# A change to a kernel

A Trainium2 kernel in raw Bass. Each change is traced through the code before it is run; then its result is given, and at the end why.

## The inputs

From the reference program:

~~~python
D_MODEL = 2048
BATCH = 1
SEQ = 256
DEPTH = 2
N_A = (DEPTH + 1) // 2
N_B = DEPTH - N_A
D_RNN = D_MODEL
LRU_BLOCK = 256
N_BLK = D_RNN // LRU_BLOCK
CONV_W = 4
LRU_C = 8.0
N_HEADS = D_MODEL // 128
NOPE_D = 128
ROPE_D = 64
QK_D = NOPE_D + ROPE_D
V_D = 128
Q_LORA = 512
KV_LORA = 512
ROPE_THETA = 10000.0
Q_BLOCK = 128
D_FF = ((8 * D_MODEL // 3 + 255) // 256) * 256
NORM_EPS = 1e-6
kernel_name = "yoco_rglru_mla_hybrid"
_drawn_inputs = setup_inputs
def setup_inputs(seed: int = 0) -> dict:
    key = jax.random.key(seed)
    ks = jax.random.split(key, 32)
    f32 = jnp.float32
    def w(k, shape, fan_in):
        return jax.random.normal(k, shape, f32) * (fan_in ** -0.5)
    def gain(k, shape):
        return 1.0 + 0.02 * jax.random.normal(k, shape, f32)
    def bias(k, shape):
        return 0.02 * jax.random.normal(k, shape, f32)
    x = jax.random.normal(ks[0], (BATCH, SEQ, D_MODEL), f32)
    offset = jax.random.randint(ks[1], (BATCH, 1), 0, 1024, dtype=jnp.int32)
    positions = offset + jnp.arange(SEQ, dtype=jnp.int32)[None, :]
    u = jax.random.uniform(ks[2], (N_A, D_RNN), f32, minval=0.9, maxval=0.999)
    a0 = u ** (1.0 / LRU_C)
    lru_lambda = jnp.log(a0) - jnp.log1p(-a0)
    return {
        "x": x,
        "positions": positions,
        "norm_mix": gain(ks[3], (DEPTH, D_MODEL)),
        "norm_ffn": gain(ks[4], (DEPTH, D_MODEL)),
        "lru_w_in": w(ks[5], (N_A, D_MODEL, 2 * D_RNN), D_MODEL),
        "lru_b_in": bias(ks[6], (N_A, 2 * D_RNN)),
        "lru_conv_w": w(ks[7], (N_A, CONV_W, D_RNN), CONV_W),
        "lru_conv_b": bias(ks[8], (N_A, D_RNN)),
        "lru_w_gate": w(ks[9], (N_A, N_BLK, LRU_BLOCK, 2 * LRU_BLOCK), LRU_BLOCK),
        "lru_b_gate": bias(ks[10], (N_A, N_BLK, 2 * LRU_BLOCK)),
        "lru_lambda": lru_lambda,
        "lru_w_out": w(ks[11], (N_A, D_RNN, D_MODEL), D_RNN),
        "lru_b_out": bias(ks[12], (N_A, D_MODEL)),
        "kv_norm_in": gain(ks[13], (D_MODEL,)),
        "w_dkv": w(ks[14], (D_MODEL, KV_LORA + ROPE_D), D_MODEL),
        "kv_latent_norm": gain(ks[15], (KV_LORA,)),
        "w_ukv": w(ks[16], (KV_LORA, N_HEADS, NOPE_D + V_D), KV_LORA),
        "k_norm": gain(ks[17], (QK_D,)),
        "w_dq": w(ks[18], (N_B, D_MODEL, Q_LORA), D_MODEL),
        "q_latent_norm": gain(ks[19], (N_B, Q_LORA)),
        "w_uq": w(ks[20], (N_B, Q_LORA, N_HEADS, QK_D), Q_LORA),
        "q_norm": gain(ks[21], (N_B, QK_D)),
        "w_o": w(ks[22], (N_B, N_HEADS * V_D, D_MODEL), N_HEADS * V_D),
        "ffn_w_in": w(ks[23], (DEPTH, D_MODEL, 2 * D_FF), D_MODEL),
        "ffn_w_out": w(ks[24], (DEPTH, D_FF, D_MODEL), D_FF),
    }
def setup_inputs(seed=0):
    import zlib
    import numpy as np
    out = dict(_drawn_inputs(seed))
    spreads = {}
    factors = {'norm_mix': 4.633,
     'norm_ffn': 2.833,
     'lru_b_gate': 8.0,
     'kv_norm_in': 8.0,
     'kv_latent_norm': 8.0,
     'k_norm': 8.0,
     'q_latent_norm': 8.0,
     'q_norm': 8.0,
     'lru_b_out': 2.974}
    for name, (base, spread) in spreads.items():
        noise = np.random.default_rng([zlib.crc32(name.encode()), seed]).standard_normal(out[name].shape)
        drawn = base * np.exp(spread * noise) if base else spread * noise
        out[name] = __import__('jax').numpy.asarray(drawn.astype(out[name].dtype))
    for name, factor in factors.items():
        out[name] = (out[name] * factor).astype(out[name].dtype)
    return out
~~~

## The kernel

This version passes the check below. Parts that the changes do not touch are left out, as marked.

~~~python
from contextlib import ExitStack
import numpy as np
import concourse.bass as bass
from concourse import mybir
F32 = mybir.dt.float32
F32R = mybir.dt.float32r
I32 = mybir.dt.int32
ALU = mybir.AluOpType
ACT = mybir.ActivationFunctionType
AX = mybir.AxisListType
P = 128
SEQ = 256
NT = SEQ // P
D = 2048
KT = D // P
FF = 5632
W = 512
KC = 4
FB = FF // W
NB = D // W
HEADS, NOPE, ROPE, QK, VD = 16, 128, 64, 192, 128
PAIRS = HEADS // 2
KV_LORA = Q_LORA = 512
DKV = KV_LORA + ROPE
# ... lines 25 to 32 left out
C_LOUT = C_GEL + 16
# ... lines 34 to 37 left out
C_PAIR = C_DQ + 4
C_WO = C_PAIR + 2 * PAIRS
# ... lines 40 to 42 left out
DOWN_C = (C_LOUT, C_DOWN0, C_WO, C_DOWN1)
DOWN_G = (4, FB, 4, FB)
DOWN_G0 = (0, 4, 4 + FB, 8 + FB)
HI0 = {"x": 0, "lru": 16, 0: 80, 1: 96, "mix": 112, 2: 128}
LO0 = {"x": 0, 0: 16, 1: 32, "mix": 48, 2: 64}
G_MIX0, G_FFN0, G_KV, G_MIX1, G_FFN1, G_CKV, G_CQ, G_KN, G_QN = 0, 16, 32, 48, 64, 80, 84, 88, 89
ROWS_A = 90
B_IN, CONV_W, CONV_B = 0, 32, 96
# ... lines 51 to 56 stand in the diff
TWO_PI += (float(2 * np.pi - sum(TWO_PI)),)
PI_DOWN = 3.1415925
def build_program(nc, a, out):
    x, positions = a["x"], a["positions"]
    ctx = ExitStack()
    with ctx:
        def sb(name, shape, dt=F32, stack=ctx):
            return stack.enter_context(nc.sbuf_tensor(name, shape, dt))
        def sem(name):
            return ctx.enter_context(nc.semaphore(name))
# ... lines 67 to 75 stand in the diff
        mask = sb("mask", [P, 3 * P])
        cols = sb("cols", [P, 3, P])
# ... lines 78 to 82 left out
        with nc.sbuf_tensor("feat", [P, 4 * FB, SEQ], F32) as feat:
# ... lines 84 to 102 left out
        with ExitStack() as over:
# ... lines 104 to 110 left out
            posf = sb("posf", [P, NT], F32, over)
            sp = sb("sp", [P, 6, KT], F32, over)
# ... lines 113 to 118 stand in the diff
        gi = gtmp[:, :, :].rearrange("p t w -> p (t w)").rearrange("p (a b) -> p a b", a=4)
        probs = utmp[:, :, :].rearrange("p a b -> p (a b)")[:, 0:2 * 3 * P].rearrange("p (e k) -> p e k", e=2)
        sq = gtmp[:, :, :].rearrange("p t w -> p (t w)")[:, 0:NT * 2 * QK].rearrange("p (t e d) -> p t e d", t=NT, e=2)
        junk = utmp[:, :, :].rearrange("p a b -> p (a b)")[:, 0:2 * W].rearrange("p (t w) -> p t w", t=NT)
        ps = [ctx.enter_context(nc.psum_tensor(f"bank{i}", [P, W], F32)) for i in range(8)]
        SS_X, SS_D, SS_T, RS = 0, 2, 10, 12
# ... lines 125 to 133 left out
        raw_in = [sem(f"raw_in{s}") for s in range(4)]
        w_hi_done = sem("w_hi_done")
        w_lo_done = sem("w_lo_done")
        chunk_used = sem("chunk_used")
# ... lines 138 to 152 left out
        rstd_done = sem("rstd_done")
        ms_done = sem("ms_done")
        act_hi_done = sem("act_hi_done")
        act_lo_done = sem("act_lo_done")
# ... lines 157 to 182 left out
        h_sq = sem("h_sq")
        silu_done = sem("silu_done")
# ... lines 185 to 191 stand in the diff
        c_rstd = sem("c_rstd")
        c_norm = sem("c_norm")
# ... lines 194 to 245 left out
        VEC_A, VEC_ALL, ROPE_ALL = 16 * 9, 16 * len(vec_loads), 16 * len(rope_in_loads)
        @block.sync
# ... lines 248 to 257 stand in the diff
            for s in range(4):
                load(0, s, tile_rows(w_in, s * KC * P, D))
            for dst, src in vec_loads[9:]:
                sp_.dma_start(dst, src, allow_slow_non_contiguous=True).then_inc(vec_bc_in, 16)
# ... lines 262 to 265 left out
            for s in range(4):
                load(C_GATE // 4, s, tile_rows(gate_rows, s * KC * P, 0))
            with sp_.Fori(0, NB) as j:
                for s in range(4):
# ... lines 270 to 290 stand in the diff
            w_ukv = a["w_ukv"].rearrange("c h d -> c (h d)")
            w_uq = a["w_uq"][0].rearrange("c h d -> c (h d)")
# ... lines 293 to 299 stand in the diff
            up(a["ffn_w_in"][1], C_UP1)
            down(a["ffn_w_out"][1], C_DOWN1, FB)
            out_v = out[0].rearrange("(t p) d -> p t d", p=P)
            for b in range(NB):
                sp_.wait_ge(h_done, 3 * NB + b + 1)
                sp_.dma_start(out_v[:, :, b * W:(b + 1) * W], h[:, :, b * W:(b + 1) * W]).then_inc(stored, 16)
            sp_.wait_ge(stored, 16 * NB)
        def col(row_tile, c):
            return cols[:, row_tile, c:c + 1]
        def stat(c, n=1):
            return stats[:, c:c + n]
        gain = {"x": G_MIX0, 0: G_FFN0, 1: G_KV, "mix": G_MIX1, 2: G_FFN1}
        def hT_psum(b, q):
            return ps[2 * b + q // 2][:, (q % 2) * SEQ:(q % 2 + 1) * SEQ]
# ... lines 314 to 331 left out
        def gate_block_done(eng, n):
            if n % 2:
                eng.wait_ge(chunk_used, C_GATE + n // 2 + 1)
            else:
                eng.wait_ge(gate_half, n // 2 + 1)
        def source_ready(eng, d, g):
            if d == 0:
                eng.wait_ge(y_done, g + 1)
            elif d == 2:
                eng.wait_ge(o_done, 2 * g + 2)
# ... lines 342 to 354 stand in the diff
            def split(m, s, of_pair=False):
                if isinstance(m, int) and 4 * m + s >= CHUNKS:
                    return
                size = chunk_size(4 * m + s if isinstance(m, int) else s + (C_PAIR if of_pair else 0))
                act.wait_ge(raw_in[s], 16 * m + 16)
                if not (isinstance(m, int) and m == 0):
                    act.wait_ge(chunk_used, 4 * m + s - 3)
                A.activation(flat_chunk(w_hi, s, size), flat_chunk(raw, s, size), ACT.Copy).then_inc(w_hi_done, 1)
            def act_tiles(kind, b):
                if kind != "x":
                    act.wait_ge(hT_mm, kind * NB + b + 1)
                for q in range(4):
                    k = 4 * b + q
                    if kind == "x":
# ... lines 369 to 374 stand in the diff
            def squares(d, b):
# ... lines 376 to 382 left out
            def stationary(d, g, slot):
                source_ready(act, d, g)
                if not isinstance(g, int) or g >= 4:
                    act.wait_ge(chunk_used, 4 * g + (DOWN_C[d] - 4))
                elif d == 2:
                    act.wait_ge(chunk_used, DOWN_C[d] - (g == 0))
# ... lines 389 to 403 stand in the diff
                            squares(d, b)
                            if b >= 1:
                                act_tiles(d, b - 1)
                        split(g + (DOWN_C[d] // 4 + 1), b)
                if DOWN_G[d] > 4:
                    group(0, act_slot(1))
                    group(1, act_slot(2))
                    with act.Fori(0, (DOWN_G[d] - 3) // 2) as i:
                        for u in range(2):
                            group(2 * i + (2 + u), act_slot(3 + u))
                else:
                    for g in range(DOWN_G[d] - 1):
# ... lines 416 to 441 stand in the diff
            act.wait_ge(x_in[1], 16)
# ... lines 443 to 449 stand in the diff
                A.activation(act_hi[:, k, :], xT_psum(0, k), ACT.Copy,
                             scale=col(0, gain["x"] + k)).then_inc(act_hi_done, 1)
# ... lines 452 to 592 left out
            def pair(m, u, live=True, mid=True, old=True, first=False, last=False):
# ... lines 594 to 616 left out
                if mid:
                    act.wait_ge(t_mm, p)
                    A.activation(knT[:, :, :].rearrange("p e s -> p (e s)"), ps[4][:, :], ACT.Copy, scale=col(0, G_KN))
                    A.activation(qnT[:, :, :].rearrange("p e s -> p (e s)"), ps[5][:, :], ACT.Copy,
                                 scale=col(0, G_QN)).then_inc(t_act, 1)
# ... lines 622 to 655 left out
            down(3)
# ... lines 657 to 668 stand in the diff
                                              in1=act_hi[:, k, :].bitcast(F32), op0=ALU.mult, op1=ALU.subtract)
            def act_tiles(kind, b):
                for q in range(4):
                    k = 4 * b + q
                    if kind == "x":
                        dve.wait_ge(act_hi_done, k + 1)
                    elif q % 2 == 0:
# ... lines 676 to 681 stand in the diff
                dve.wait_ge(chunk_used, DOWN_C[d] + 4 * (DOWN_G[d] - 1) + b + 1)
# ... lines 683 to 688 left out
            def stationary(g, slot, n):
# ... lines 690 to 704 stand in the diff
                            update(d, b)
                            if d < 3 and b >= 1:
                                act_tiles(d, b - 1)
                        split(g + (DOWN_C[d] // 4 + 1), b)
                if DOWN_G[d] > 4:
                    group(0, act_slot(1))
                    group(1, act_slot(2))
                    with dve.Fori(0, (DOWN_G[d] - 3) // 2) as i:
# ... lines 713 to 718 left out
                if d < 3:
                    dve.wait_ge(h_sq, NB * (d + 1))
                    if d:
                        dve.wait_ge(rstd_done, d)
# ... lines 723 to 748 stand in the diff
                n_prep[0] += 1
# ... lines 750 to 752 left out
            V.tensor_tensor_reduce(xn[:, 0, :], h[:, 0, :], h[:, 0, :], 1.0, 0.0, ALU.mult, ALU.add,
                                   stat(SS_X)).then_inc(x_sq[0], 1)
# ... lines 755 to 765 left out
            def columns(r, n_rows):
                dve.wait_ge(cols_mm, r + 1)
                V.tensor_copy(cols[:, r, 0:n_rows], ps[3 + r][:, 0:n_rows]).then_inc(cols_done, 1)
            dve.wait_ge(ident_done, 1)
            dve.wait_ge(x_rstd, 1)
            V.tensor_scalar(diag[:, 0, :], ident[:, :], stat(RS), None, ALU.mult).then_inc(x_diag, 1)
            columns(0, ROWS_A)
            V.tensor_scalar(xn[:, 0, W:D], h[:, 0, W:D], stat(RS), None, ALU.mult).then_inc(xn_dve, 1)
            dve.wait_ge(x_rstd, 2)
            V.tensor_scalar(diag[:, 1, :], ident[:, :], stat(RS + 1), None, ALU.mult).then_inc(x_diag, 1)
            def first_split(kk):
                if kk < KC - 1:
# ... lines 778 to 784 stand in the diff
                lo_tile(k, xT_psum(0, k), col(0, gain["x"] + k)).then_inc(act_lo_done, 1)
# ... lines 786 to 801 left out
            def convolve(j):
                for w in (3, 2, 1, 0):
                    for q in range(4):
                        k = 4 * j + q
                        tap = col(1, CONV_W + KT * w + k)
                        src, dst = utmp[:, q, w:w + SEQ], feat[:, k, :]
# ... lines 808 to 817 left out
            for n in range(C_REC, C_GATE):
# ... lines 819 to 827 left out
                if n == 5:
                    dve.wait_ge(lam_exp, 1)
                    y, s1, s2, q1 = sp[:, 1, :], sp[:, 3, :], sp[:, 4, :], sp[:, 5, :]
# ... lines 831 to 1096 left out
        def _(pe):
            T = nc.tensor
            def products(outs, k, t_of, s, kk, c0, width, first, last):
                for t in range(NT):
                    hi, lo = (buf[:, k, t * P:(t + 1) * P] for buf in (act_hi, act_lo))
                    passes = ((hi, w_hi), (hi, w_lo), (lo, w_hi))
                    for n, (x_part, w_part) in enumerate(passes):
                        wp = t_of(w_part, s, kk)[:, c0:c0 + width]
# ... lines 1105 to 1111 stand in the diff
                    if kk == at and between:
                        between()
                    i = products(outs, k0 + kk, rows_of, s, kk, 0, width, first and kk == 0, last and kk == KC - 1)
                i.then_inc(chunk_used, 1)
            def transpose_h(d, b):
                pe.wait_ge(h_done, d * NB + b + 1)
                for q in range(4):
                    for t in range(NT):
# ... lines 1120 to 1138 stand in the diff
                        pe.wait_ge(q_norm, PAIRS)
                    elif d == 2 and b == 2:
# ... lines 1141 to 1157 stand in the diff
                    with pe.Fori(0, (DOWN_G[d] - 3) // 2) as i:
                        for u in range(2):
                            group(2 * i + (2 + u), act_slot(2 + u))
                else:
# ... lines 1162 to 1193 stand in the diff
            def transpose_x(b):
                if b == 0:
                    pe.wait_ge(x_diag, 2)
                else:
                    pe.wait_ge(act_lo_done, 4 * b)
# ... lines 1199 to 1212 left out
            transpose_x(0)
            def lru_tiles(idx, s, kks, move, first, last):
# ... lines 1215 to 1221 stand in the diff
                return i
            def in_tiles(idx, s, kks):
                return lru_tiles(idx, s, kks, lambda kk: (act_hi[:, 4 * s + kk, :], act_lo[:, 4 * s + kk, :]),
                                 s == 0 and kks[0] == 0, s == 3 and kks[-1] == 3)
            def in_block(idx, m):
                for s in range(4):
                    pe.wait_ge(w_lo_done, 4 * m + s + 1)
                    in_tiles(idx, s, range(4)).then_inc(chunk_used, 1)
# ... lines 1230 to 1395 left out
    result = run_bass_kernel_spmd(nc, [feeds], core_ids=[0])
    return result.results[0]["out"]
~~~

## The check

Each version is built for the chip and then run in the instruction-level simulator with its race detector on. The run must end, and the outputs must be finite and agree with the reference within bounds. A version can fail by a data race, a semaphore race, a deadlock, NaN or inf, wrong values, a read of memory that it has not written, or a refusal by the build. The simulator fills memory that was never written with NaN and refuses most reads of bytes that still belong to an earlier tile.

## Change 1, to the kernel above

~~~diff
--- before.py
+++ after.py
@@ -51,6 +51,12 @@
 ROWS_B = 112
 B_GATE, LAM = 0, 32
 ROWS_C = 48
+LO_TILES = 18
+LO_AT = (0, 10, 6, 14)
+SIDE_AT = 12
+S_UNITS = (2, 4, 6)
+FIRST_ORDER = (2, 0, 1, 3)
+S_BLOCKS = FB - 1
 def act_slot(g):
     return 4 * g if g < 2 else 8 + 4 * (g % 2)
 TWO_PI = (6.28125, float(np.floor((2 * np.pi - 6.28125) * 2 ** 20) / 2 ** 20))
@@ -67,9 +73,19 @@
         h = sb("h", [P, NT, D])
         act_hi = sb("act_hi", [P, KT, SEQ], F32R)
         act_lo = sb("act_lo", [P, KT, SEQ], F32R)
-        raw = sb("raw", [P, 4, KC, W])
-        w_hi = sb("w_hi", [P, 4, KC, W], F32R)
-        w_lo = sb("w_lo", [P, 4, KC, W], F32R)
+        with nc.sbuf_tensor("raw", [P, 4, KC, W], F32) as raw_t:
+            pass
+        raw_lo_t = sb("raw_lo", [P, 4, KC, W], F32R)
+        w_hi_t = sb("w_hi", [P, 4, KC, W], F32R)
+        with nc.sbuf_tensor("t_raw", [P, LO_TILES, W], F32) as t_raw:
+            pass
+        w_lo_t = sb("w_lo", [P, LO_TILES, W], F32R)
+        raw, raw_lo, w_hi = ([t[:, s, :, :] for s in range(4)] for t in (raw_t, raw_lo_t, w_hi_t))
+        w_lo = [w_lo_t[:, LO_AT[s]:LO_AT[s] + KC, :] for s in range(4)]
+        def side_tiles(t, r):
+            return t[:, SIDE_AT + 3 * r:SIDE_AT + 3 * r + 3, :].rearrange("p a n -> p (a n)").rearrange(
+                "p (j r c) -> p j r c", j=3, r=4)
+        s_hi, s_lo = side_tiles(w_lo_t, 0), side_tiles(w_lo_t, 1)
         gtmp = sb("gtmp", [P, NT, W])
         utmp = sb("utmp", [P, 4, 260])
         ident = sb("ident", [P, P])
@@ -113,6 +129,9 @@
             diag = sb("diag", [P, NT, P], F32, over)
         feat = sb("feat_all", [P, 4 * FB, SEQ])
         flat = feat[:, :, :].rearrange("p a b -> p (a b)")
+        side_a = feat[:, 32:38, :].rearrange("p (j k) s -> p j k s", j=3)
+        side = feat[:, 38:44, :].rearrange("p a s -> p (a s)").rearrange("p (j r c) -> p j r c", j=3, r=4)
+        mix = utmp[:, :, :].rearrange("p a b -> p (a b)")[:, 0:2 * W].rearrange("p (t w) -> p t w", t=NT)
         xn = flat[:, 0:NT * D].rearrange("p (t d) -> p t d", t=NT)
         ckr = flat[:, 0:NT * DKV].rearrange("p (t d) -> p t d", t=NT)
         cq = flat[:, 5 * SEQ:5 * SEQ + NT * Q_LORA].rearrange("p (t d) -> p t d", t=NT)
@@ -185,7 +204,18 @@
         g_done = sem("g_done")
         gT_mm = sem("gT_mm")
         gT_act = sem("gT_act")
-        gT_dve = sem("gT_dve")
+        side_copied = sem("side_copied")
+        side_done = sem("side_done")
+        u_side = sem("u_side")
+        side_hi = sem("side_hi")
+        side_lo = sem("side_lo")
+        t_sum = sem("t_sum")
+        sum_hi = sem("sum_hi")
+        p1_done = sem("p1_done")
+        u_step = sem("u_step")
+        u_done = sem("u_done")
+        c_gate = sem("c_gate")
+        r_done = sem("r_done")
         ckr_done = sem("ckr_done")
         c_sq = sem("c_sq")
         cq_sq = sem("cq_sq")
@@ -248,10 +278,10 @@
         def _(sp_):
             for t in range(NT):
                 sp_.dma_start(h[:, t, :], x[0, t * P:(t + 1) * P, :]).then_inc(x_in[t], 16)
-            def load(m, s, src, dst=None):
+            def load(m, s, src, dst=None, in_place=False):
                 if not (isinstance(m, int) and m == 0):
-                    sp_.wait_ge(w_lo_done, 4 * m + s - 3)
-                sp_.dma_start(raw[:, s, :, :] if dst is None else dst, src).then_inc(raw_in[s], 16)
+                    sp_.wait_ge(chunk_used if in_place else w_lo_done, 4 * m + s - 3)
+                sp_.dma_start(raw[s] if dst is None else dst, src).then_inc(raw_in[s], 16)
             def tile_rows(w, r, c, width=W):
                 return w[r:r + KC * P, :].rearrange("(k p) n -> p k n", p=P)[:, :, bass.ds(c, width)]
             w_in = a["lru_w_in"][0]
@@ -270,21 +300,29 @@
                     load(j + C_GEL // 4, s, tile_rows(w_in, s * KC * P, j * W))
             def down(w, c0, groups):
                 by_group = w.rearrange("(g k p) n -> p g k n", k=KC, p=P)
-                with sp_.Fori(0, groups) as g:
+                if groups == FB:
+                    for n, b in enumerate(FIRST_ORDER):
+                        load(c0 // 4, n, by_group[:, 0, :, b * W:(b + 1) * W], in_place=True)
+                with sp_.Fori(int(groups == FB), groups) as g:
                     for b in range(NB):
                         src = by_group[:, bass.ds(g, 1), :, b * W:(b + 1) * W]
                         load(g + c0 // 4, b, src.rearrange("p g k n -> p (g k) n"))
             def up(w, c0):
-                with sp_.Fori(0, FB) as i:
-                    for c in range(8):
-                        col = i * W + (c // 4) * FF
-                        load(2 * i + (c0 // 4 + c // 4), c % 4, tile_rows(w, (c % 4) * KC * P, col))
+                by_half = w.rearrange("(k p) (f n) -> p f k n", p=P, f=2)
+                def unit(i, u, at, in_place):
+                    load(2 * i + ((c0 + u) // 4), u % 4, by_half[:, :, 2 * u:2 * u + 2, at],
+                         raw[u % 4].rearrange("p (f k) n -> p f k n", f=2), in_place)
+                for u in range(8):
+                    unit(0, u, slice(0, W), u >= 4)
+                with sp_.Fori(1, FB) as i:
+                    for u in range(8):
+                        unit(i, u, bass.ds(i * W, W), True)
             down(a["lru_w_out"][0], C_LOUT, 4)
             up(a["ffn_w_in"][0], C_UP0)
             down(a["ffn_w_out"][0], C_DOWN0, FB)
             for j in range(8):
                 src = a["w_dkv"][2 * j * P:(2 * j + 2) * P, :].rearrange("(k p) n -> p k n", p=P)
-                dst = raw[:, j % 4, :, :].rearrange("p k n -> p (k n)")[:, 0:2 * DKV]
+                dst = raw[j % 4].rearrange("p k n -> p (k n)")[:, 0:2 * DKV]
                 load((C_DKV + j) // 4, j % 4, src, dst.rearrange("p (k n) -> p k n", k=2))
             for s in range(4):
                 load(C_DQ // 4, s, tile_rows(a["w_dq"][0], s * KC * P, 0))
@@ -293,7 +331,7 @@
             with sp_.Fori(0, PAIRS // 2) as i:
                 for u in range(2):
                     load(i + C_PAIR // 4, 2 * u, tile_rows(w_ukv, 0, i * (2 * W) + u * W))
-                    dst = raw[:, 2 * u + 1, :, :].rearrange("p k n -> p (k n)")[:, 0:KC * 2 * QK]
+                    dst = raw[2 * u + 1].rearrange("p k n -> p (k n)")[:, 0:KC * 2 * QK]
                     load(i + C_PAIR // 4, 2 * u + 1, tile_rows(w_uq, 0, i * (4 * QK) + u * 2 * QK, 2 * QK),
                          dst.rearrange("p (k n) -> p k n", k=KC))
             down(a["w_o"][0], C_WO, 4)
@@ -342,13 +380,22 @@
             else:
                 f0 = FB * (d // 2)
                 eng.wait_ge(gT_act, g + (f0 + 1))
-                eng.wait_ge(gT_dve, g + (f0 + 1))
         def chunk_size(n):
             if C_DKV <= n < C_DQ:
                 return 2 * DKV
             return KC * 2 * QK if C_PAIR <= n < C_WO and n % 2 else KC * W
         def flat_chunk(buf, s, size):
-            return buf[:, s, :, :].rearrange("p k n -> p (k n)")[:, 0:size]
+            return buf[s].rearrange("p k n -> p (k n)")[:, 0:size]
+        def is_sum(i, u):
+            return u in S_UNITS and not (isinstance(i, int) and i in (0, FB))
+        def unit_no(f, i, u):
+            return 3 * i + (3 * (S_BLOCKS * f - 1) + S_UNITS.index(u))
+        def banks_of(odd):
+            return (ps[4:8], ps[0:4]) if odd else (ps[0:4], ps[4:8])
+        def sum_tiles(t, s):
+            return t[:, LO_AT[s]:LO_AT[s] + 3, :]
+        def sum_hi_tiles(s):
+            return w_lo_t[:, LO_AT[s] + 3:LO_AT[s] + 6, :]
         @block.scalar
         def _(act):
             A = nc.scalar
@@ -369,6 +416,11 @@
                         act.wait_ge(xT_mm, k + 1)
                     A.activation(act_hi[:, k, :], xT_psum(b, q) if kind == "x" else hT_psum(b, q), ACT.Copy,
                                  scale=col(0, gain[kind] + k)).then_inc(act_hi_done, 1)
+                    if kind in (0, 2) and b and q == 1:
+                        for n in range(2):
+                            i = A.activation(side_a[:, b - 1, n, :], hT_psum(b, n), ACT.Copy,
+                                             scale=col(0, gain[kind] + 4 * b + n))
+                        i.then_inc(side_copied, 1)
                     if kind == 1 and q % 2:
                         A.activation(feat[:, k - 1:k + 1, :].rearrange("p a b -> p (a b)"), ps[2 * b + q // 2][:, :],
                                      ACT.Copy).then_inc(hT_copied, 1)
@@ -389,15 +441,28 @@
                 else:
                     act.wait_ge(chunk_used, DOWN_C[d] - 3 + g)
                 A.activation(act_hi[:, slot:slot + 4, :], feat[:, bass.ds(4 * g, 4), :], ACT.Copy).then_inc(st_hi, 1)
-            def gT_out(i, n):
+            def gT_out(i, n, banks):
                 act.wait_ge(gT_mm, n)
-                A.activation(feat[:, bass.ds(4 * i, 2), :], ps[4][:, :].rearrange("p (a b) -> p a b", a=2),
-                             ACT.Copy).then_inc(gT_act, 1)
+                for a, bank in enumerate(banks):
+                    e = A.activation(feat[:, bass.ds(4 * i + 2 * a, 2), :],
+                                     bank[:, :].rearrange("p (a b) -> p a b", a=2), ACT.Copy)
+                e.then_inc(gT_act, 1)
+            def split_sums(m, s, q):
+                act.wait_ge(raw_in[s], 16 * m + 16)
+                act.wait_ge(chunk_used, 4 * m + s - 3)
+                A.activation(w_hi[s][:, 0:2, :], raw[s][:, 0:2, :], ACT.Copy)
+                A.activation(w_hi[s][:, 3, :], raw[s][:, 3, :], ACT.Copy)
+                act.wait_ge(t_sum, 3 * q + 1)
+                A.activation(sum_hi_tiles(s)[:, 0:2, :], sum_tiles(t_raw, s)[:, 0:2, :], ACT.Copy).then_inc(sum_hi, 1)
+                act.wait_ge(t_sum, 3 * q + 2)
+                A.activation(w_hi[s][:, 2, :], raw[s][:, 2, :], ACT.Copy).then_inc(sum_hi, 1)
+                act.wait_ge(t_sum, 3 * q + 3)
+                A.activation(sum_hi_tiles(s)[:, 2, :], sum_tiles(t_raw, s)[:, 2, :], ACT.Copy).then_inc(w_hi_done, 1)
             def down(d):
                 def group(g, slot_next, last=False):
                     for b in range(NB):
-                        if b == 0 and isinstance(g, int) and g == 0 and d in (1, 3):
-                            gT_out(FB - 1, FB * (d // 2) + FB)
+                        if b == 1 and isinstance(g, int) and g == 0 and d in (1, 3):
+                            gT_out(FB - 1, FB * (d // 2) + FB, ps[6:8])
                         if b == 0 and not last:
                             stationary(d, g + 1, slot_next)
                         if last and d < 3:
@@ -416,26 +481,47 @@
                         group(g, act_slot(g + 1))
                 group(DOWN_G[d] - 1, None, last=True)
             def up(f, c0, d):
-                def body(i, first):
-                    for c in range(8):
-                        if c == 1 and first:
-                            act_tiles(d, 3)
-                        if c == 0 and not first:
-                            gT_out(i - 1, i + FB * f)
-                        if c == 3:
-                            act.wait_ge(chunk_used, 8 * i + (c0 + 4))
-                            if first:
-                                act.wait_ge(rstd_done, d + 1)
+                def silu(t, src):
+                    return A.activation(gtmp[:, t, :], src, ACT.Silu, scale=stat(RS + 2 * (d + 1) + t))
+                def following(i, u):
+                    i, u = i + u // 4, (u + 4) % 8
+                    if is_sum(i, u):
+                        split_sums(2 * i + ((c0 + u) // 4), u % 4, unit_no(f, i, u))
+                    else:
+                        split(2 * i + ((c0 + u) // 4), u % 4)
+                def body(i, odd):
+                    result, shared = banks_of(odd)
+                    for u in range(8):
+                        if u == 0:
+                            gT_out(i - 1, i + FB * f, shared[0:2])
+                        if u == 6:
+                            act.wait_ge(chunk_used, 8 * i + (c0 + 7))
+                            A.activation(gtmp[:, 0, :], shared[0][:, :], ACT.Copy).then_inc(p1_done, 1)
+                        if u == 7:
                             for t in range(NT):
-                                k = A.activation(gtmp[:, t, :], ps[t][:, :], ACT.Silu,
-                                                 scale=stat(RS + 2 * (d + 1) + t))
+                                act.wait_ge(c_gate, 2 * i + (2 * S_BLOCKS * f - 1 + t))
+                                k = silu(t, gtmp[:, t, :])
                             k.then_inc(silu_done, 1)
-                        split(2 * i + ((c0 + c + 4) // 4), c % 4)
-                        if c == 5 and isinstance(i, int) and i == FB - 1:
+                        following(i, u)
+                        if u == 5 and isinstance(i, int) and i == FB - 1:
                             stationary(d + 1, 0, act_slot(0))
-                body(0, True)
-                with act.Fori(1, FB - 1) as i:
-                    body(i, False)
+                for u in range(8):
+                    if u == 1:
+                        act_tiles(d, 3)
+                    if u == 3:
+                        act.wait_ge(side_done, f + 1)
+                        A.activation(s_hi, side, ACT.Copy).then_inc(side_hi, 1)
+                    if u == 7:
+                        act.wait_ge(chunk_used, c0 + 8)
+                        act.wait_ge(rstd_done, d + 1)
+                        for t in range(NT):
+                            k = silu(t, ps[2 * t][:, :])
+                        k.then_inc(silu_done, 1)
+                    following(0, u)
+                with act.Fori(0, S_BLOCKS // 2 - 1) as j:
+                    body(2 * j + 1, True)
+                    body(2 * j + 2, False)
+                body(FB - 2, True)
                 body(FB - 1, False)
             for dst, src in vec_loads[:9]:
                 act.dma_start(dst, src, allow_slow_non_contiguous=True).then_inc(vec_in, 16)
@@ -443,7 +529,7 @@
             A.activation(xn[:, 1, :], h[:, 1, :], ACT.Square, accum_out=stat(SS_X + 1)).then_inc(x_sq[1], 1)
             def first_split(kk):
                 act.wait_ge(raw_in[0], 16)
-                A.activation(w_hi[:, 0, kk, :], raw[:, 0, kk, :],
+                A.activation(w_hi[0][:, kk, :], raw[0][:, kk, :],
                              ACT.Copy).then_inc(w_hi_done if kk == KC - 1 else w0_hi, 1)
             def first_tile(k):
                 act.wait_ge(xT_mm, k + 1)
@@ -657,12 +743,12 @@
         @block.vector
         def _(dve):
             V = nc.vector
-            def split(m, s, of_pair=False):
+            def split(m, s, of_pair=False, to=w_lo):
                 if isinstance(m, int) and 4 * m + s >= CHUNKS:
                     return
                 size = chunk_size(4 * m + s if isinstance(m, int) else s + (C_PAIR if of_pair else 0))
                 dve.wait_ge(w_hi_done, 4 * m + s + 1)
-                V.tensor_tensor(flat_chunk(w_lo, s, size), flat_chunk(raw, s, size),
+                V.tensor_tensor(flat_chunk(to, s, size), flat_chunk(raw, s, size),
                                 flat_chunk(w_hi, s, size).bitcast(F32), ALU.subtract).then_inc(w_lo_done, 1)
             def lo_tile(k, src, g):
                 return V.scalar_tensor_tensor(out=act_lo[:, k, :], in0=src, scalar=g,
@@ -676,6 +762,8 @@
                         dve.wait_ge(act_hi_done, HI0[kind] + k + 2)
                         if kind == 1:
                             dve.wait_ge(hT_copied, k // 2 + 1)
+                        elif b and q == 0:
+                            dve.wait_ge(side_copied, 3 * (kind // 2) + b)
                     lo_tile(k, xT_psum(b, q) if kind == "x" else hT_psum(b, q),
                             col(0, gain[kind] + k)).then_inc(act_lo_done, 1)
             def update(d, b):
@@ -690,15 +778,30 @@
                 dve.wait_ge(st_hi, n)
                 V.tensor_tensor(act_lo[:, slot:slot + 4, :], feat[:, bass.ds(4 * g, 4), :],
                                 act_hi[:, slot:slot + 4, :].bitcast(F32), ALU.subtract).then_inc(st_lo, 1)
-            def gT_out(i, n):
-                dve.wait_ge(gT_mm, n)
-                V.tensor_copy(feat[:, bass.ds(4 * i + 2, 2), :],
-                              ps[5][:, :].rearrange("p (a b) -> p a b", a=2)).then_inc(gT_dve, 1)
+            def sums(m, s, q):
+                dve.wait_ge(raw_in[s], 16 * m + 16)
+                dve.wait_ge(chunk_used, 4 * m + s - 3)
+                t13, t4 = sum_tiles(t_raw, s)[:, 0:2, :], sum_tiles(t_raw, s)[:, 2, :]
+                V.tensor_tensor(t13[:, 0, :], raw[s][:, 0, :], raw[s][:, 2, :], ALU.add)
+                V.tensor_tensor(t13[:, 1, :], raw[s][:, 2, :], raw[s][:, 3, :], ALU.add).then_inc(t_sum, 1)
+                dve.wait_ge(t_sum, 3 * q + 1)
+                V.tensor_tensor(raw[s][:, 2, :], t13[:, 0, :], raw[s][:, 3, :], ALU.add).then_inc(t_sum, 1)
+                dve.wait_ge(t_sum, 3 * q + 2)
+                V.tensor_tensor(t4, raw[s][:, 2, :], raw[s][:, 1, :], ALU.add).then_inc(t_sum, 1)
+            def split_sums(m, s, q):
+                dve.wait_ge(sum_hi, 2 * q + 1)
+                V.tensor_tensor(sum_tiles(w_lo_t, s)[:, 0:2, :], sum_tiles(t_raw, s)[:, 0:2, :],
+                                sum_hi_tiles(s)[:, 0:2, :].bitcast(F32), ALU.subtract)
+                dve.wait_ge(sum_hi, 2 * q + 2)
+                dve.wait_ge(t_sum, 3 * q + 3)
+                V.tensor_tensor(flat_chunk(raw_lo, s, KC * W), flat_chunk(raw, s, KC * W),
+                                flat_chunk(w_hi, s, KC * W).bitcast(F32), ALU.subtract)
+                dve.wait_ge(w_hi_done, 4 * m + s + 1)
+                V.tensor_tensor(sum_tiles(w_lo_t, s)[:, 2, :], sum_tiles(t_raw, s)[:, 2, :],
+                                sum_hi_tiles(s)[:, 2, :].bitcast(F32), ALU.subtract).then_inc(w_lo_done, 1)
             def down(d):
                 def group(g, slot_next, last=False):
                     for b in range(NB):
-                        if b == 0 and isinstance(g, int) and g == 0 and d in (1, 3):
-                            gT_out(FB - 1, FB * (d // 2) + FB)
                         if b == 0 and not last:
                             stationary(g + 1, slot_next, g + (DOWN_G0[d] + 2))
                         if last:
@@ -723,26 +826,91 @@
                     V.tensor_reduce(stat(SS_T, 2), stat(SS_D, NT * NB).rearrange("p (t b) -> p t b", t=NT),
                                     AX.X, ALU.add).then_inc(ms_done, 1)
             def up(f, c0, d):
-                def body(i, first):
-                    for c in range(8):
-                        if c == 1 and first:
-                            act_tiles(d, 3)
-                        if c == 0 and not first:
-                            gT_out(i - 1, i + FB * f)
-                        if c == 7:
-                            dve.wait_ge(chunk_used, 8 * i + (c0 + 8))
-                            dve.wait_ge(silu_done, i + (FB * f + 1))
-                            for t in range(NT):
-                                k = V.scalar_tensor_tensor(out=gtmp[:, t, :], in0=ps[2 + t][:, :],
-                                                           scalar=stat(RS + 2 * (d + 1) + t), in1=gtmp[:, t, :],
-                                                           op0=ALU.mult, op1=ALU.mult)
-                            k.then_inc(g_done, 1)
-                        if c == 6 and isinstance(i, int) and i == FB - 1:
-                            stationary(0, act_slot(0), DOWN_G0[d + 1] + 1)
-                        split(2 * i + ((c0 + c + 4) // 4), c % 4)
-                body(0, True)
-                with dve.Fori(1, FB - 1) as i:
-                    body(i, False)
+                def gated(t, src):
+                    return V.scalar_tensor_tensor(out=gtmp[:, t, :], in0=src, scalar=stat(RS + 2 * (d + 1) + t),
+                                                  in1=gtmp[:, t, :], op0=ALU.mult, op1=ALU.mult)
+                def following(i, u):
+                    i, u = i + u // 4, (u + 4) % 8
+                    m, s = 2 * i + ((c0 + u) // 4), u % 4
+                    if isinstance(i, int) and i == FB:
+                        if u == 1:
+                            dve.wait_ge(chunk_used, c0 + 8 * FB - 1)
+                        split(m, s)
+                    elif is_sum(i, u):
+                        if u != S_UNITS[0]:
+                            sums(m, s, unit_no(f, i, u))
+                        split_sums(m, s, unit_no(f, i, u))
+                    else:
+                        split(m, s, to=raw_lo)
+                def shared_out(i, shared):
+                    n = 2 * i + (2 * S_BLOCKS * f - 2)
+                    dve.wait_ge(p1_done, i + S_BLOCKS * f)
+                    V.tensor_tensor(mix[:, 0, :], gtmp[:, 0, :], shared[2][:, :], ALU.add).then_inc(u_step, 1)
+                    dve.wait_ge(u_step, n + 1)
+                    V.tensor_tensor(gtmp[:, 1, :], mix[:, 0, :], shared[3][:, :], ALU.add).then_inc(u_step, 1)
+                    dve.wait_ge(u_step, n + 2)
+                    V.tensor_tensor(mix[:, 1, :], gtmp[:, 1, :], shared[1][:, :], ALU.add)
+                    V.tensor_tensor(mix[:, 0, :], mix[:, 0, :], shared[1][:, :], ALU.add).then_inc(u_done, 1)
+                    dve.wait_ge(u_done, i + (FB * f + 1))
+                def result_out(i, result):
+                    dve.wait_ge(chunk_used, 8 * i + (c0 + 8))
+                    for t in range(NT):
+                        V.tensor_tensor(gtmp[:, t, :], gtmp[:, t, :], result[2 * t][:, :], ALU.add).then_inc(c_gate, 1)
+                    for t in range(NT):
+                        k = V.tensor_tensor(mix[:, t, :], result[2 * t + 1][:, :], mix[:, t, :], ALU.subtract)
+                    k.then_inc(r_done, 1)
+                    dve.wait_ge(r_done, i + S_BLOCKS * f)
+                    dve.wait_ge(silu_done, i + (FB * f + 1))
+                    for t in range(NT):
+                        k = gated(t, mix[:, t, :])
+                    k.then_inc(g_done, 1)
+                def body(i, odd):
+                    result, shared = banks_of(odd)
+                    for u in range(8):
+                        if u == 6:
+                            shared_out(i, shared)
+                            if isinstance(i, int) and i == FB - 1:
+                                stationary(0, act_slot(0), DOWN_G0[d + 1] + 1)
+                            else:
+                                sums(2 * i + (c0 // 4 + 2), 2, unit_no(f, i + 1, 2))
+                            if not (isinstance(i, int) and i == FB - 1):
+                                continue
+                        if u == 7:
+                            result_out(i, result)
+                            if not (isinstance(i, int) and i == FB - 1):
+                                following(i, 6)
+                        following(i, u)
+                for u in range(8):
+                    if u == 1:
+                        act_tiles(d, 3)
+                    if u == 2:
+                        dve.wait_ge(side_copied, 3 * f + 3)
+                        a11, a21 = side_a[:, :, 0, 0:P], side_a[:, :, 0, P:SEQ]
+                        a12, a22 = side_a[:, :, 1, 0:P], side_a[:, :, 1, P:SEQ]
+                        V.tensor_tensor(side[:, :, 0, :], a22, a21, ALU.subtract).then_inc(u_side, 1)
+                        V.tensor_tensor(side[:, :, 2, :], a11, a21, ALU.subtract)
+                        dve.wait_ge(u_side, 2 * f + 1)
+                        V.scalar_tensor_tensor(out=side[:, :, 1, :], in0=side[:, :, 0, :], scalar=-1.0, in1=a11,
+                                               op0=ALU.mult, op1=ALU.subtract).then_inc(u_side, 1)
+                        dve.wait_ge(u_side, 2 * f + 2)
+                        V.tensor_tensor(side[:, :, 3, :], a12, side[:, :, 1, :], ALU.add).then_inc(side_done, 1)
+                    if u == 4:
+                        dve.wait_ge(side_hi, f + 1)
+                        V.tensor_tensor(s_lo, side, s_hi.bitcast(F32), ALU.subtract).then_inc(side_lo, 1)
+                    if u == 6:
+                        sums(c0 // 4 + 2, 2, unit_no(f, 1, 2))
+                        continue
+                    if u == 7:
+                        dve.wait_ge(chunk_used, c0 + 8)
+                        dve.wait_ge(silu_done, FB * f + 1)
+                        gated(0, ps[1][:, :]).then_inc(u_done, 1)
+                        gated(1, ps[3][:, :]).then_inc(g_done, 1)
+                        following(0, 6)
+                    following(0, u)
+                with dve.Fori(0, S_BLOCKS // 2 - 1) as j:
+                    body(2 * j + 1, True)
+                    body(2 * j + 2, False)
+                body(FB - 2, True)
                 body(FB - 1, False)
             n_prep = [0]
             def step(ins):
@@ -778,7 +946,7 @@
                     dve.wait_ge(w0_hi, kk + 1)
                 else:
                     dve.wait_ge(w_hi_done, 1)
-                V.tensor_tensor(w_lo[:, 0, kk, :], raw[:, 0, kk, :], w_hi[:, 0, kk, :].bitcast(F32),
+                V.tensor_tensor(w_lo[0][:, kk, :], raw[0][:, kk, :], w_hi[0][:, kk, :].bitcast(F32),
                                 ALU.subtract).then_inc(w_lo_done if kk == KC - 1 else w0_lo, 1)
             def first_tile(k):
                 dve.wait_ge(act_hi_done, k + 1)
@@ -1105,7 +1273,7 @@
                         i = T.matmul(outs[t], x_part, wp, start=first and n == 0, stop=last and n == 2)
                 return i
             def chunk_rows(buf, s, kk):
-                return buf[:, s, kk, :]
+                return buf[s][:, kk, :]
             def chunk(m, s, outs, k0, first, last, width=W, rows_of=chunk_rows, between=None, at=2):
                 pe.wait_ge(w_lo_done, 4 * m + s + 1)
                 for kk in range(KC):
@@ -1120,19 +1288,19 @@
                         k = 4 * b + q
                         i = T.transpose(hT_psum(b, q)[:, t * P:(t + 1) * P], h[:, t, k * P:(k + 1) * P], ident[:, :])
                 i.then_inc(hT_mm, 1)
-            def down_block(d, g, slot, b, first=False, last=False, between=None):
-                if b == 0:
+            def down_block(d, g, slot, b, first=False, last=False, between=None, n=None):
+                n = b if n is None else n
+                if n == 0:
                     pe.wait_ge(st_lo, g + (DOWN_G0[d] + 1))
                 if first:
                     if d == 0:
                         pe.wait_ge(act_hi_done, HI0[0] - 4 * (b < 2))
-                    elif d in (1, 3) and b == 0:
-                        pe.wait_ge(silu_done, FB * (d // 2 + 1))
-                    elif d in (1, 3) and b == 1:
-                        pe.wait_ge(g_done, FB * (d // 2 + 1))
                     elif d in (1, 3) and b == 2:
+                        pe.wait_ge(u_done, FB * (d // 2 + 1))
+                    elif d in (1, 3) and b < 2:
+                        pe.wait_ge(r_done, S_BLOCKS * (d // 2 + 1))
+                    elif d in (1, 3):
                         pe.wait_ge(gT_act, FB * (d // 2 + 1))
-                        pe.wait_ge(gT_dve, FB * (d // 2 + 1))
                     elif d == 2 and b == 0:
                         pe.wait_ge(v_done, PAIRS)
                     elif d == 2 and b == 1:
@@ -1141,17 +1309,20 @@
                         pe.wait_ge(s_max, 2 * PAIRS)
                     elif d == 2 and b == 3:
                         pe.wait_ge(o_done, PAIRS)
-                chunk(g + DOWN_C[d] // 4, b, (ps[2 * b][:, :], ps[2 * b + 1][:, :]), slot, first, last,
+                chunk(g + DOWN_C[d] // 4, n, (ps[2 * b][:, :], ps[2 * b + 1][:, :]), slot, first, last,
                       between=between)
-                if first and b == 0 and d in (1, 3):
-                    transpose_g(FB * (d // 2) + FB)
+                if first and n == 1 and d in (1, 3):
+                    transpose_g(FB * (d // 2) + FB, ps[6:8])
                 if last and d < 3 and b >= 1:
                     transpose_h(d, b - 1)
             def down(d):
                 def group(g, slot, first=False, last=False):
                     for b in range(NB):
                         down_block(d, g, slot, b, first, last)
-                if d != 2:
+                if d in (1, 3):
+                    for n, b in enumerate(FIRST_ORDER):
+                        down_block(d, 0, act_slot(0), b, first=True, n=n)
+                elif d == 0:
                     group(0, act_slot(0), first=True)
                 if DOWN_G[d] > 4:
                     group(1, act_slot(1))
@@ -1162,32 +1333,70 @@
                     for g in range(1, DOWN_G[d] - 1):
                         group(g, act_slot(g))
                 group(DOWN_G[d] - 1, act_slot(DOWN_G[d] - 1), last=True)
-            def transpose_g(n):
+            def transpose_g(n, banks):
                 pe.wait_ge(g_done, n)
                 for q in range(4):
                     for t in range(NT):
-                        i = T.transpose(ps[4 + q // 2][:, (q % 2) * SEQ + t * P:(q % 2) * SEQ + (t + 1) * P],
+                        i = T.transpose(banks[q // 2][:, (q % 2) * SEQ + t * P:(q % 2) * SEQ + (t + 1) * P],
                                         gtmp[:, t, q * P:(q + 1) * P], ident[:, :])
                 i.then_inc(gT_mm, 1)
+            def product(bank, x, w, first, last):
+                for n, (x_part, w_part) in enumerate(((x[0], w[0]), (x[0], w[1]), (x[1], w[0]))):
+                    i = T.matmul(bank[:, :], x_part, w_part, start=first and n == 0, stop=last and n == 2)
+                return i
+            def x_tile(k, t):
+                return tuple(buf[:, k, t * P:(t + 1) * P] for buf in (act_hi, act_lo))
+            def plain_unit(u, result, first, last, ks=(0, 1)):
+                s = u % 4
+                for kk in ks:
+                    for t in range(NT):
+                        for half in range(2):
+                            w = tuple(buf[s][:, 2 * half + kk, :] for buf in (w_hi, raw_lo))
+                            i = product(result[2 * t + half], x_tile(2 * u + kk, t), w, first and kk == 0,
+                                        last and kk == 1)
+                return i
+            def sum_unit(u, result, shared, gT_needed):
+                s, j, first, last = u % 4, S_UNITS.index(u), u == S_UNITS[0], u == S_UNITS[-1]
+                own = [tuple(buf[s][:, n, :] for buf in (w_hi, raw_lo)) for n in range(4)]
+                t1, t3, t4 = ((sum_hi_tiles(s)[:, n, :], sum_tiles(w_lo_t, s)[:, n, :]) for n in range(3))
+                s1, s2, s3, s4 = ((s_hi[:, j, r, :], s_lo[:, j, r, :]) for r in range(4))
+                b11, b21, t2, b22 = own
+                product(result[0], x_tile(2 * u + 1, 0), b21, False, False)
+                product(result[2], x_tile(2 * u + 1, 1), t4, False, False)
+                product(result[1], s4, b22, False, False)
+                product(shared[2], s2, t2, first, last)
+                product(shared[3], s3, t3, first, last)
+                if first:
+                    pe.wait_ge(gT_act, gT_needed)
+                product(shared[0], x_tile(2 * u, 0), b11, first, last)
+                return product(shared[1], s1, t1, first, last)
             def up(f, c0, d):
-                def body(i, first):
-                    for c in range(8):
-                        if first and c < 4:
-                            pe.wait_ge(act_lo_done, LO0[d] + 4 * (c + 1))
-                        if c == 0 and not first:
-                            pe.wait_ge(silu_done, i + FB * f)
-                        if c == 4 and not first:
-                            pe.wait_ge(g_done, i + FB * f)
-                        bank = 2 * (c // 4)
-                        chunk(2 * i + ((c0 + c) // 4), c % 4, (ps[bank][:, :], ps[bank + 1][:, :]), 4 * (c % 4),
-                              c % 4 == 0, c % 4 == 3)
-                        if c == 1 and first:
-                            transpose_h(d, 3)
-                        if c == 0 and not first:
-                            transpose_g(i + FB * f)
-                body(0, True)
-                with pe.Fori(1, FB) as i:
-                    body(i, False)
+                def body(i, odd):
+                    result, shared = banks_of(odd)
+                    for u in range(8):
+                        if u == 0:
+                            pe.wait_ge(u_done, i + FB * f)
+                        if u == S_UNITS[0]:
+                            pe.wait_ge(side_lo, f + 1)
+                        pe.wait_ge(w_lo_done, 8 * i + (c0 + u + 1))
+                        if u in S_UNITS:
+                            e = sum_unit(u, result, shared, i + FB * f)
+                        elif u == 1:
+                            plain_unit(u, result, False, False, (0,))
+                            transpose_g(i + FB * f, shared[0:2])
+                            e = plain_unit(u, result, False, False, (1,))
+                        else:
+                            e = plain_unit(u, result, u == 0, u == 7)
+                        e.then_inc(chunk_used, 1)
+                for u in range(8):
+                    pe.wait_ge(act_lo_done, LO0[d] + max(8, 2 * u + 2))
+                    pe.wait_ge(w_lo_done, c0 + u + 1)
+                    plain_unit(u, ps[0:4], u == 0, u == 7).then_inc(chunk_used, 1)
+                    if u == 1:
+                        transpose_h(d, 3)
+                with pe.Fori(0, S_BLOCKS // 2) as j:
+                    body(2 * j + 1, True)
+                    body(2 * j + 2, False)
             def columns(r, n_rows):
                 T.transpose(ps[3 + r][:, 0:n_rows], rows[0:n_rows, r, :],
                             ident[0:n_rows, 0:n_rows]).then_inc(cols_mm, 1)
@@ -1215,7 +1424,7 @@
                 for kk in kks:
                     x_hi, x_lo = move(kk)
                     for q in range(4):
-                        wh, wl = (buf[:, s, kk, q * P:(q + 1) * P] for buf in (w_hi, w_lo))
+                        wh, wl = (buf[s][:, kk, q * P:(q + 1) * P] for buf in (w_hi, w_lo))
                         for n, (w_part, x_part) in enumerate(((wh, x_hi), (wh, x_lo), (wl, x_hi))):
                             i = T.matmul(lru_bank(idx, q), w_part, x_part, start=first and kk == kks[0] and n == 0,
                                          stop=last and kk == kks[-1] and n == 2)
~~~

### Trace

1. Hunks in order.
- Constants: `LO_TILES`, `LO_AT`, `SIDE_AT`, `S_UNITS`, `FIRST_ORDER`, `S_BLOCKS`.
- Buffers: `raw_lo` is laid over `raw` and `w_lo_t` (18 tiles) over `t_raw`; lists replace the 4-D buffers; `s_hi`/`s_lo` are views of `w_lo_t`.
- `side_a`, `side` are views of feat tiles 32-43; `mix` is a view of `utmp`.
- Twelve semaphores replace `gT_dve`.
- Sync: `load(..., in_place)`, a reordered first `down` group, a two-half `up` layout.
- Helpers: `is_sum`, `unit_no`, `banks_of`, sum-tile views; `gT_dve` leaves `source_ready`.
- ACT: side copies, `gT_out` over two banks, `split_sums`, new `up`, list indexing in `first_split`.
- DVE: `split(..., to=w_lo)`, a `side_copied` wait, `sums`, `split_sums`, new `up`.
- PE: `FIRST_ORDER` blocks, `transpose_g` banks, `plain_unit`, `sum_unit`, new `up`.

2. Space. In bytes per partition: h, act_hi and act_lo 49152; raw_lo and w_hi 65536; w_lo 36864; gtmp 4096; utmp 4160; ident 512; mask and cols 3072; feat 45056. The sum is 208448, and 208 KiB is 212992. Growth is 4096. Lines 78-82 are left out, so the total cannot be completed; about 4,400 bytes remain for what they hold.

3. Does the seven-product algebra hold? Raw tiles are b11, b21, b12, b22 (index 2f+k). `sums` gives t1=b11+b12, t3=b12+b22, t2=t1+b22 and t4=t2+b21. The side terms are s1=a22-a21, s2=-s1-a11, s3=a11-a21 and s4=a12+s2.
- Gate half 0: a11·b11+a12·b21, correct.
- Gate half 1: P1+s2t2+s3t3+a22t4 reduces to a21b11+a22b21, correct.
- Up half 0: s4b22-(P1+s2t2+s1t1) reduces to a11b12+a12b22, correct.
- Up half 1: -(P1+s2t2+s3t3+s1t1) reduces to a21b12+a22b22, correct.

4. Counts in `up`. For f=0, i=1: `p1_done` wait 1; `u_step` waits 1 and 2; `c_gate` waits 1 and 2; `r_done` 1; `u_done` 2, with block 0 having given 1; `silu_done` 2. For i=10 these are 10; 19 and 20; 19 and 20; 10; 11; 11. For f=1 the offsets are 10 or 20 for the sum-block semaphores and 11 for the per-block ones. `unit_no(0,1,2)` is 0 and `unit_no(1,1,2)` is 30, after 30 units. All agree.

5. Bank hand-over. Block 1 uses ps[4:8] as result and ps[0:4] as shared. Block 0's unit 7 waited for `act_lo_done` at 16 past LO0, so banks 4-7 are drained of hT. `transpose_g` writes shared[0:2] after `g_done`, which follows block 0's DVE reads. `sum_unit` waits `gT_act` before overwriting them. Block 10 has result ps[0:4]; the first down blocks wait `u_done` for banks 4-5, `r_done` for banks 0-3 and `gT_act` for banks 6-7. Each bank's last reader comes before the matching increment. No PSUM conflict appears here.

6. Do the side copies collide with DVE reads of bank 2b? ACT re-reads `hT_psum(b, 0)` and `hT_psum(b, 1)`. The DVE takes `dve.wait_ge(side_copied, 3 * (kind // 2) + b)` at q=0, before its first read of that bank. That wait keeps the two engines apart, as the Trainium skill requires per bank and quadrant.

7. Can units 2 and 6 cross-block? DVE `sums` for the next block's unit 2 waits chunk_used 8i+c0+7, which is unit 6 done; it is issued before `result_out`. ACT's `following(i, 6)` needs its `t_sum` and then gives the silu that `result_out` waits for. No cycle.

8. `w_lo_t` overlaps at the end of `up`. Slot 1 (tiles 10-13) overlaps sum tiles 9-11 and the side tiles. `dve.wait_ge(chunk_used, c0 + 8 * FB - 1)` covers unit 6, the last reader. Slot 0 waits, through `w_hi_done`, for unit 4; slot 2 for unit 6; slot 3 follows slot 1's wait. These are ordered.

9. Which buffer receives the low part of each `up` chunk? PE's `plain_unit` reads `buf[s][:, 2 * half + kk, :] for buf in (w_hi, raw_lo)` for every plain unit, block 0's units 0 to 7 included. In DVE `up`, `following(0, u)` for u=0..3 splits units 4..7 with `split(m, s, to=raw_lo)`. Nothing in DVE `up` splits units 0..3 of block 0.

10. Those four chunks are split in the preceding `down`, in its last group: `split(g + (DOWN_C[d] // 4 + 1), b)`. For d=0, g=3, this is chunks C_UP0+0 to C_UP0+3 (m one past the last down group). That line lies between hunks (old 705-722 map to 18 unchanged new lines), so it has no `to` argument. The new default is `to=w_lo`, so low parts land in `w_lo[0..3]`.

11. What then stands in `raw_lo[0..3]`? It shares the address of `raw`, which the DMA filled with the full weights. No printed line subtracts `w_hi` in place there before PE reads. `load` for units 4-7 waits `chunk_used`, so the full weights remain through PE's read. For the weights PE waits only `w_lo_done`, which the misplaced split satisfies, so it proceeds without a race or a hang.

12. Effect. Units 0-3 of block 0 compute x_hi·w_hi + x_hi·raw + x_lo·w_hi, about twice the true product, over k tiles 0-7 of 16 and 512 gate plus 512 up columns. The bytes are written and finite, so no NaN and no unwritten read. The same holds for d=2 before the second `up`. The gate and up values of feature columns 0-511 are therefore badly wrong (silu of a distorted sum, times a distorted up), and enter `down` and the residual.

13. The opposite transition is consistent: at the end of `up`, `split(m, s)` writes `w_lo`, and `down`'s `chunk` reads `w_lo`. Only the entry into `up` mismatches.

14. Weighing. The mismatch is certain on every schedule, in both FFNs; it is silent until outputs are compared. The incomplete space total is the only earlier risk seen, and only a possible one. The forecast is finite but wrong output.

Verdict before the run: it gives wrong values (chance of passing: 5 in 100).

### Result

The version read memory that it had not written, or went out of bounds.

~~~text
RuntimeError: Attempt to read data for sbuf tensor raw_lo (id: 10) accessed memory that's potentially conflicting with
  - raw (line 76, 
~~~

## Trying a fix

Steps 9 to 11 found it. The cut message refuses a read of `raw_lo` on bytes that `raw`, made at line 76, still owns: the Vector engine's `down` splits block 0's units 0 to 3 into `w_lo`, while `plain_unit` reads `raw_lo`. That split needs `to=raw_lo` before each `up`.

~~~diff
--- before.py
+++ after.py
@@ -809,5 +809,5 @@
                             if d < 3 and b >= 1:
                                 act_tiles(d, b - 1)
-                        split(g + (DOWN_C[d] // 4 + 1), b)
+                        split(g + (DOWN_C[d] // 4 + 1), b, to=raw_lo if last and d in (0, 2) else w_lo)
                 if DOWN_G[d] > 4:
                     group(0, act_slot(1))
~~~

The last groups of d = 0 and d = 2 now write all four slots of `raw_lo` before `w_lo_done` releases `plain_unit`. The in-place write follows `w_hi_done`, and the loads of units 4 to 7 already wait on `chunk_used`. No count or space changes, and d = 1 keeps `w_lo` for its next chunks. What remains is a second fault in the sum blocks, which the stop hid, or the rounding of the seven products. Chance of passing: 72 in 100.

The patched version passed the check.

The patched version passed, so the check found no second fault behind the first, and the seven products stay within its bounds. It was not run on a chip. The patch cures the fault: the `raw_lo` slots now hold the low parts that `plain_unit` reads. It keeps the whole change and adds no wait. The d = 0 and d = 2 halves were not tested apart, and the printed code shows no other place to mend.

## Why change 1 failed

The deciding rule is the check's: most reads of bytes that still belong to an earlier tile are refused, this one among them, and a DMA write through the earlier name leaves them with that tile. Before the change, low parts went to `w_lo` in both `down` and `up`, so no name had to switch between phases. A chip (not run) would be harmed too: by the code it would add x_hi times the full weights in place of x_hi times the low parts.

The trace in hindsight. Steps 9 to 11 reached the real cause, and the patched version changes exactly the line quoted in step 10. The forecast failed in step 12, which says "The bytes are written and finite, so no NaN and no unwritten read", and in step 14, which calls the mismatch "silent until outputs are compared".

Both steps assumed that any earlier write to the address makes a read legal. Step 11 had already established that the DMA wrote those bytes as `raw`, while PE reads them as `raw_lo`. Asking under which name the bytes were last written would have given the refused read, which comes before any output can be compared.

Step 12's arithmetic, about twice the product over k tiles 0 to 7, describes what the code would compute on a chip, not what the check meets first. Step 2's space sum recounts to 208448 bytes, and the error came from a read at run time, not from lack of space.

To carry over. When a change lays a second tensor over a buffer and moves a result into it, check for every reader, including the first trip fed by the preceding phase, that the bytes were last written under the name being read. In this simulator a missed rewrite that leaves the bytes last written under another name shows, for most reads, as a refused read before it shows as wrong values.
